# Modulated block with gated recurrences, chunked attention and a routed expert layer

A Trainium2 kernel in raw Bass, and a series of changes to it. Each change is traced through the code, then its result is given.

One SBUF tensor, `arena`, is cut into fixed views by `at`, and views of different phases share bytes; hand-placed semaphores are the only ordering between the engines. A loop over eight heads runs the recurrence and attention branches, then a projection forms the residual `x1`, the normalised `xn`, the router logits and the expert order. The expert stage runs seven units, then a loop of `n_pairs` two-expert items, then a last item of four experts. SP streams `w1`, `w3` and `w2` tiles of 4096 floats through an eight-slot ring and calls `free` before it reuses a place, while PE multiplies, ACT applies Silu and copies PSUM out, and DVE builds one-hots and gates. Per-item counters carry an offset of one, so `this(u)` is u + 2 and `last(u)` is u + 1; counters with two steps per item use `this(u, d)` = 2u + d + 3.

## The inputs

The reference program's inputs, by name, type and shape:

~~~text
x: float32 [1, 256, 1024]
c: float32 [1, 1024]
ctx: float32 [1, 256, 1024]
c_ctx: float32 [1024]
w_mod: float32 [1, 1024, 6144]
b_mod: float32 [1, 6144]
norm1_g: float32 [1, 1024]
w_in: float32 [1, 1024, 9216]
conv_w: float32 [1, 4, 1024]
conv_b: float32 [1, 1024]
lru_wa: float32 [1, 2, 8, 128, 128]
lru_ba: float32 [1, 2, 1024]
lru_wx: float32 [1, 2, 8, 128, 128]
lru_bx: float32 [1, 2, 1024]
lru_lam: float32 [1, 2, 1024]
hg_lb: float32 [2, 1024]
hg_norm_g: float32 [1, 1024]
w_proj_a: float32 [1, 1024, 1024]
w_proj_b: float32 [1, 1024, 1024]
w_out: float32 [1, 1024, 1024]
norm2_g: float32 [1, 1024]
w_rg: float32 [1, 1024, 4]
b_rg: float32 [1, 4]
w_re: float32 [1, 1024, 32]
b_re: float32 [1, 32]
w1: float32 [1, 32, 1024, 512]
w3: float32 [1, 32, 1024, 512]
w2: float32 [1, 32, 512, 1024]
final_g: float32 [1024]
~~~

## The kernel

This version passes the check below. Parts that the changes do not touch are left out, as marked.

~~~python
import concourse.bass as bass
from concourse import mybir
from contextlib import ExitStack
D = 1024
P = 128
KT = D // P
T = 256
GW = 64
ROWS = T // GW
HEADS = 8
CH = 32
NCH = T // CH
MID = CH // 2
EPS = 1e-6
NE = 32
NG = 4
EPG = NE // NG
F = 512
SLOTS = 64
NARROW = 32
FIXED = 4
TOP = 4
UNITS = [(e, 2) for e in range(0, FIXED, 2)] + [(c0, 4) for c0 in range(FIXED, NE - TOP - 4, 4)]
NU = len(UNITS)
C_LAST = NE - TOP - 4
C_ITEM = NE - TOP
N_EXTRA = 16
COLS = NE + N_EXTRA + 2
BIG = 1e30
BLK = {"a": 0, "ay": 1, "q": 2, "ff": 3, "fb": 4, "v": 5, "og": 6, "ga": 7, "gb": 8}
ORDER = ["a", "q", "ay", "ff", "fb", "v", "og", "ga", "gb"]
SHARED = {"ay": "q", "ga": "og"}
V_CW, V_CB, V_BA, V_BX, V_LAM, V_LB, V_HG, V_N1, V_N2 = 0, 4, 5, 7, 9, 11, 13, 14, 15
V_NSP, V_PSP, V_LBV, V_OML = 16, 18, 20, 21
NV = 22
SLOT = 4096
PRO_ORDER = (0, 2, 1, 3)
A_WBLK = 0
A_WLRU = 9 * 1024
A_WMOD = A_WLRU + 512
A_PRO = 7680
A_R = A_WMOD + 4096
A_YA = 6 * SLOT
A_CS = A_YA - 256
A_YB = A_YA + 2048
A_GA = A_YB + 2048
A_GB = A_GA + 2048
A_HT = A_GB + 2048
EDGE = 6
TU = T + 2
A_MG = A_HT + KT * (EDGE + 2 * T)
A_T = A_MG + 2048
ARENA = A_T + 11784
RING = tuple(SLOT * i for i in (1, 2, 3, 4, 5, 6, 0, 7))
def build(nc, x, c, ctx_in, c_ctx, w_mod, b_mod, norm1_g, w_in, conv_w, conv_b, lru_wa, lru_ba, lru_wx, lru_bx,
          lru_lam, hg_lb, hg_norm_g, w_proj_a, w_proj_b, w_out, norm2_g, w_rg, b_rg, w_re, b_re,
          w1, w3, w2, final_g, out):
    f32 = mybir.dt.float32
    u32 = mybir.dt.uint32
    i32 = mybir.dt.int32
    ACT = mybir.ActivationFunctionType
    ALU = mybir.AluOpType
    AX = mybir.AxisListType
    with ExitStack() as es:
        arena = es.enter_context(nc.sbuf_tensor("arena", [P, ARENA], f32))
        def at(start, *shape):
            n = 1
            for s in shape:
                n *= s
            v = arena[:, start:start + n]
            if len(shape) == 2:
                v = v.rearrange("p (a b) -> p a b", a=shape[0])
            if len(shape) == 3:
                v = v.rearrange("p (a b c) -> p a b c", a=shape[0], b=shape[1])
            return v
        def sb(name, *shape, dt=f32):
            return es.enter_context(nc.sbuf_tensor(name, [P, *shape], dt))
        sems = {}
        def S(name):
            if name not in sems:
                sems[name] = es.enter_context(nc.semaphore(name))
            return sems[name]
        ident = sb("ident", P)
        head_tab = sb("head_tab", 5 * P)
        mean_w = head_tab[:, 4 * P:]
        ones = sb("ones", T)
        resets = head_tab[:, 0:T]
        causal = [head_tab[:, T + P * d:T + P * d + P] for d in range(2)]
        before = sb("before", P)
        slot_no = sb("slot_no", SLOTS)
        prows = at(A_T + 5120, 2, P)
        par = sb("par", NV, HEADS)
        par2 = sb("par2", 64)
        quad = sb("quad", 2)
        modA = sb("modA", 16, 2)
        modB = sb("modB", 32)
        aff1 = sb("aff1", 2, KT)
        aff2 = sb("aff2", KT)
        ssq = sb("ssq", 4)
        rstd = sb("rstd", 4)
        hp = sb("hp", NV)
        etot = sb("etot", 2, NCH)
        w_rt = sb("w_rt", KT, NG + NE)
        b_rt = sb("b_rt", NG + NE)
        spt = sb("spt", 5, 16)
        ids_i = sb("ids_i", COLS, dt=i32)
        n_i = sb("n_i", 1, dt=i32)
        eps_t = sb("eps_t", 1)
        sd = sb("sd", 2)
        zeros = sb("zeros", NCH)
        cw = sb("cw", 2, NE)
        octet = sb("octet", 8)
        bank = [es.enter_context(nc.psum_tensor(f"bank{i}", [P, 512], f32)) for i in range(8)]
        PJ = [bank[0], bank[1]]
        GT = [bank[2], bank[3]]
        TB, KB, AB, OB = bank[4:8]
        h_ct = at(A_HT, KT, EDGE + 2 * T)
        wblk = {n: at(A_WBLK + 1024 * i, KT, P) for i, n in enumerate(ORDER)}
        wlru = at(A_WLRU, 4, P)
# ... lines 120 to 123 left out
        merged = at(A_MG, KT, T)
        tok = at(A_T, 4, D)
        junk = at(A_YA, 4, D)
        o = A_T
        a_pad = at(o, T + 3)
        a_edge = at(o + T + 4, EDGE + 4)
# ... lines 130 to 157 left out
        wp = [[at(2048 * b + 1024 * j, KT, P) for j in range(2)] for b in range(2)]
        wo = at(A_T, KT, D)
        xr = at(A_HT, 2, D)
        x1 = at(A_HT + 2048, 2, D)
        gate1, gate2, fin_g = (at(A_T + 8192 + 1024 * j, D) for j in range(3))
        spread = at(A_T + 11264, 240)
        turned = at(A_T + 11504, KT, 2 * 8)
        diag = at(A_HT + 3072, KT, P)
        w_sh = at(A_HT + 3072, KT, NG + NE)
        m1 = [at(A_HT + 2048 + 512 * b, T) for b in range(2)]
        m2 = [at(A_HT + 2048 + 512 * b + 256, T) for b in range(2)]
        junk2 = at(A_GB, 2, D)
        xn = at(A_MG, 2, D)
        x1T = at(A_GA, KT, T)
        o = A_T + SLOT
        xg = at(o, KT, P)
        o += 1024
        hot = at(o, 2, P)
        o += 256
        hotw = at(o, 2, P)
        o += 256
        sh = at(o, F)
        o += 512
        ct = at(o, 2, P)
        lg = at(o, 2, NG + NE)
        rt_g = at(o + 72, 2, 4, NG)
        rcol = at(o + 104, 16, 2)
        o += 256
        gm = at(o, F)
        order = at(o, NE - FIXED, NE)
        o += 512
        gT = at(o, 4, P)
        o += 512
        ys = at(o, 2, F)
        table = at(o, NE, NE)
        rt = at(o, 12, 2, NE)
        o += 1024
        rank = at(o, 2, NE)
        o += 2 * NE
        rk, ck = (at(o + 2 * COLS * i, 2, COLS) for i in range(2))
        o += 4 * COLS
        cnt, key, pos, cap, over, start, end, lift = (at(o + NE * i, NE) for i in range(8))
        o += 8 * NE
        ids_f = at(o, COLS)
        o += COLS
        n_f = at(o, 10)
        o += 10
        mod_pk = at(o, 2, KT)
        o += 2 * KT
        assert o <= A_T + 9216
        picked = at(A_T + 11264, N_EXTRA, NE)
        table2 = head_tab[:, 0:N_EXTRA * NE].rearrange("p (a b) -> p a b", a=N_EXTRA)
        dev = at(A_T + 11264, 2, P)
        ring = [at(o, SLOT) for o in RING]
        KINDS = ("w1", "w3", "w2")
        LOADS = [(u, k, b) for u, (_, n) in enumerate(UNITS) for k in KINDS for b in range(n)]
        PLACE = {load: i % len(RING) for i, load in enumerate(LOADS)}
        LOOP, LAST = NU, NU + 1
        n_loop = [(len(LOADS) + i) % len(RING) for i in range(6)]
        n_last = [(len(LOADS) + 6 + i) % len(RING) for i in range(len(RING) - 6)]
        n_last = (2 * (n_last + n_loop))[:12]
        PLACE.update({(LOOP, k, b): n_loop[2 * i + b] for i, k in enumerate(KINDS) for b in range(2)})
        PLACE.update({(LAST, k, b): n_last[4 * i + b] for i, k in enumerate(KINDS) for b in range(4)})
        def wslot(kind, b, u):
            return ring[PLACE[u, kind, b]]
        def wtile(kind, b, u):
            return wslot(kind, b, u).rearrange("p (k n) -> p k n", n=D if kind == "w2" else F)
        def arrived(u):
            return 16 * sum(UNITS[v][1] for v in range(u % 2, u + 1, 2))
        def per_expert(v, n):
            return v.rearrange("p t (e s) -> p t e s", e=n)
        ACC = [[bank[0], bank[1]], [bank[2], bank[3]]]
        UX, VY, CY, GX = bank[4:8]
# ... lines 231 to 237 left out
        wpa_v, wpb_v, wo_v = (w[0].rearrange("(k p) n -> p k n", p=P) for w in (w_proj_a, w_proj_b, w_out))
        w1_v, w3_v, w2_v = (w[0].rearrange("e (p k) n -> e p (k n)", p=P) for w in (w1, w3, w2))
        rows = [(conv_w[0], 4), (conv_b, 1), (lru_ba[0], 2), (lru_bx[0], 2), (lru_lam[0], 2), (hg_lb, 2),
                (hg_norm_g, 1), (norm1_g, 1), (norm2_g, 1)]
        def this(h, d=None):
            return h + 2 if d is None else 2 * h + d + 3
        def last(h, d=None):
            return h + 1 if d is None else 2 * h + d + 1
        def chunks(v):
            return v.rearrange("p (c s) -> p c s", s=CH)
        def per_chunk(v):
            return v.unsqueeze(2).to_broadcast([P, v.shape[1], CH])
        HEAD_SEMS = ("a_mm q_mm ff_mm fb_mm v_mm og_mm gb_mm mod_mm rms_mm a_out sq_out ay_out ff_out fb_out "
                     "v_out og_out ga_out gb_out osq_out orms_out hp_out conv_out qs_out ya_out mod_out modr_out on_out "
                     "yb_out").split()
        DIR_SEMS = ("kdt_mm att_mm inter_mm rg_out "
                     " ig_out tz_out ln_out aa_out exps_out ec_out e4_out e1_out kdT_out sqrt_out g_out lc_out w_out prod_k prod_q att_out fac_out lv_out q0_out scan_out iu_out b_out kdc_out qe3_out ra_mm ix_mm").split()
        MOE_SEMS = "m1 m3 mtc mtg hotc sh gm ctc gtc hw".split()
        EXP_SEMS = "my mx ysc xgc mc".split()
        block = es.enter_context(nc.Block())
        @block.sync
        def _(sp):
# ... lines 260 to 312 left out
                sp.dma_start(xr[:, t, :], x_cm[32 * t:32 * t + 32]).then_inc(S("xr_in"), 16)
            sp.dma_start(fin_g, final_g[None, :].to_broadcast([P, D])).then_inc(S("xr_in"), 16)
            src = {"w1": w1_v, "w3": w3_v, "w2": w2_v}
            def free(u, kind):
                if kind == "w2":
                    sp.wait_ge(S("my"), this(u, 1))
                else:
                    sp.wait_ge(S({"w1": "m1", "w3": "m3"}[kind]), this(u))
            def chosen(column):
                return sp.value_load(ids_i[0:1, column], min_val=0, max_val=NE - 1)
            for n, (at_u, k, b) in enumerate(LOADS):
                c0, wide = UNITS[at_u]
                if n == 5:
                    sp.wait_ge(S("proj_mm1"), KT // 2)
                if n == 7:
                    sp.wait_ge(S("rt_mm"), 1)
                    sp.wait_ge(S("ssq_out"), 8)
                if k == "w1" and b == 0:
                    if c0 == FIXED:
                        sp.wait_ge(S("ids_ready"), 1)
                    experts = [c0 + i if c0 < FIXED else chosen(slice(c0 + i, c0 + i + 1)) for i in range(wide)]
                if n >= len(RING):
                    free(*LOADS[n - len(RING)][:2])
                sp.dma_start(wslot(k, b, at_u), src[k][experts[b]]).then_inc(S(f"in_{k}_{at_u % 2}"), 16)
            sp.wait_ge(S("items_ready"), 1)
            n_pairs = sp.value_load(n_i[0:1, 0:1], min_val=TOP // 2, max_val=(TOP + N_EXTRA) // 2)
            with sp.Fori(0, n_pairs) as p:
                experts = [chosen(bass.ds(p * 2 + (C_ITEM + b), 1)) for b in range(2)]
                for k, freed in zip(KINDS, ("w3", "w3", "w2")):
                    free(p + (NU - 1), freed)
                    for b in range(2):
                        sp.dma_start(wslot(k, b, LOOP), src[k][experts[b]]).then_inc(S(f"in_{k}_0"), 16)
            experts = [chosen(slice(C_LAST + b, C_LAST + b + 1)) for b in range(4)]
            taken = {place: k for (u, k, b), place in PLACE.items() if u == LOOP}
            for k in KINDS:
                for half in range(2 if k == "w2" else 1):
                    for b in range(4):
                        place = PLACE[LAST, k, b]
                        if half == 0 and place in taken:
                            free(n_pairs + (NU - 1), taken[place])
                        elif half == 0 and k == "w2":
                            free(n_pairs + NU, "w1")
                        if half == 0:
                            taken.pop(place, None)
                        if k == "w2":
                            part = slice(2 * D * half, 2 * D * half + 2 * D)
                            sp.dma_start(wslot(k, b, LAST)[:, part], src[k][experts[b]][:, part]).then_inc(
# ... lines 360 to 368 left out
        def _(pool):
            for const in (ident, resets, causal[0], causal[1], before, ones):
                i = pool.memset(const[:], 1.0)
            i.then_inc(S("consts"), 1)
            pool.wait_ge(S("consts"), 1)
            def keep(v, base, pattern, per_partition, op=ALU.is_ge):
                return pool.affine_select(out=v, in_=v, compare_op=op, fill=0.0, base=base, pattern=pattern,
                                          channel_multiplier=per_partition)
            keep(ident[:], 0, [[1, P]], -1, ALU.is_equal).then_inc(S("ident_set"), 1)
            pool.memset(mean_w[:], 1.0 / P)
            pool.memset(resets[:, 0:T:CH], 0.0)
            keep(before[:], -1, [[1, P]], -1)
            keep(causal[0][:], 0, [[1, P]], -1)
            keep(causal[1][:], 0, [[-1, P]], 1).then_inc(S("consts"), 1)
            pool.iota(slot_no[:], pattern=[[1, SLOTS]], base=0, channel_multiplier=0,
                      allow_small_or_imprecise_dtypes=True).then_inc(S("consts"), 1)
# ... lines 385 to 401 left out
                def gates(d):
                    pool.wait_ge(S("ig_out"), this(h, d))
                    pool.wait_ge(S("conv_out"), this(h))
                    pool.tensor_tensor(ig[d], ig[d], u, ALU.mult).then_inc(S("iu_out"), 1)
# ... lines 406 to 414 left out
                def inputs(d):
                    pool.wait_ge(S("sqrt_out"), this(h, d))
                    pool.wait_ge(S("iu_out"), this(h, d))
                    pool.tensor_tensor(tz[d], tz[d], ig[d], ALU.mult).then_inc(S("b_out"), 1)
# ... lines 419 to 431 left out
        def _(pe):
            mm = pe.matmul
            LATE = 2
            def down_k(dst, w, rhs, first=0, end=KT):
                for k in range(first, end):
                    i = mm(dst, w(k), rhs(k), start=k == 0, stop=k == KT - 1)
                return i
# ... lines 439 to 442 left out
            def turn_tokens(first, end):
                for k in range(first, end):
# ... lines 445 to 450 left out
                    i.then_inc(S("tok_T"), 1)
            def mod_rows(dst, w):
                for k in range(KT):
                    r = 32 * (k % 4)
                    i = mm(dst[r:r + 32, :], csil[:, k].rearrange("p s r -> p (s r)"), w[:, k, :],
                           start=k < 4, stop=k >= 4)
                return i
            def mod_sums(dst, picks, rows_):
                n = picks.shape[1]
                for m in range(4):
                    i = mm(dst[:, n * m:n * m + n], rows_[:, P * m:P * m + P], picks, start=True, stop=True)
                return i
            def pro_rows(n):
                i = PRO_ORDER[n]
                pe.wait_ge(S(f"pro_in{i}"), 16)
                mod_rows(bank[2 + n], wpro[i]).then_inc(S("pro_rows"), 1)
            def pro_sums(n):
                i = PRO_ORDER[n]
                pe.wait_ge(S("pro_part"), n + 1)
                return mod_sums(bank[6 + n // 2][:, 8 * i:8 * i + 8], quad[:], wpro[i][:, 0, :])
# ... lines 471 to 486 left out
            with pe.Fori(0, HEADS) as h:
# ... lines 488 to 490 left out
                W = lambda n: (lambda k: wblk[n][:, k, :])
                def loaded(n, times=1):
                    pe.wait_ge(S("in_" + n), (h + 1) * (16 * times))
# ... lines 494 to 504 left out
                def decayed_keys_T(d):
                    pe.wait_ge(S("kdc_out"), this(h, d))
                    pe.wait_ge(S("kdT_out"), last(h, d))
                    for t in range(2):
                        i = pe.transpose((TB, KB)[d][:, P * t:P * t + P], ec[d][:, P * t:P * t + P], ident[:])
                    i.then_inc(S("kdt_mm"), 1)
# ... lines 511 to 591 left out
                pe.wait_ge(S("att_out"), this(h, 1))
                mm(AB[:, 0:T], mean_w[:], osq, start=True, stop=True).then_inc(S("rms_mm"), 1)
            pe.wait_ge(S("ya_out"), this(HEADS - 1))
            pe.wait_ge(S("ga_out"), this(HEADS - 1))
# ... lines 596 to 626 left out
            def w_out_half(t, hf):
                for k in range(KT):
                    if (t, hf) == (0, 0) and k >= KT - 2:
                        pe.wait_ge(S(f"merged_out{k % 2}"), KT // 2)
                    i = mm(bank[(4, 0)[t] + hf][:], merged[:, k, P * t:P * t + P],
                           wo[:, k, 512 * hf:512 * hf + 512], start=k == 0, stop=k == KT - 1)
                i.then_inc(S("wo_mm"), 1)
            def turn_x1(t):
                for hf in range(2):
# ... lines 636 to 642 left out
            def logits(t):
                return down_k(bank[5][:, 64 * t:64 * t + NG + NE], lambda k: x1T[:, k, P * t:P * t + P],
                              lambda k: w_rt[:, k, :])
# ... lines 646 to 673 left out
            def gather(half):
                for k in range(4):
                    kt = 4 * half + k
                    for t in range(2):
                        i = mm((GX if half else UX)[:, P * k:P * k + P], xn[:, t, P * kt:P * kt + P],
                               hot[:, t, :], start=t == 0, stop=t == 1)
                i.then_inc(S("mx"), 1)
# ... lines 681 to 689 left out
            def down(acc, hf, u, n, rows_=range(F // P)):
                w = P // n
                for f in rows_:
                    for b in range(n):
                        i = mm(acc[w * b:w * b + w, :], gT[:, f, w * b:w * b + w],
                               wtile("w2", b, u)[:, f, 512 * hf:512 * hf + 512], start=f == 0, stop=f == F // P - 1)
                return i
# ... lines 697 to 705 left out
            def add_x1():
                pe.wait_ge(S("dev_out"), 1)
                for t in range(2):
                    for hf in range(2):
                        mm(ACC[t][hf][:], dev[:, t, :], by_row(xn[:, t, :])[:, 64 * hf:64 * hf + 64, :], start=False,
                           stop=False, skip_group_check=True)
            def ups(u, q, g, n, loaded):
                pe.wait_ge(S("in_w1_" + loaded[0]), loaded[1])
                up(UX, "w1", u, n, g).then_inc(S("m1"), 1)
                if u > 0:
                    combine(q - 1, u - 1)
                if u == 3:
                    add_x1()
                pe.wait_ge(S("in_w3_" + loaded[0]), loaded[1])
                up(VY, "w3", u, n).then_inc(S("m3"), 1)
                pe.wait_ge(S("hw"), this(q))
                for t in range(2):
                    i = pe.transpose(CY[:, P * t:P * t + P], hotw[:, t, :], ident[:])
                i.then_inc(S("mtc"), 1)
                pe.wait_ge(S("gm"), this(q))
                for f in range(F // P):
                    i = pe.transpose(GX[:, P * f:P * f + P], gm[:, P * f:P * f + P], ident[:])
# ... lines 728 to 738 left out
            pe.wait_ge(S("hotc"), 2)
            pe.wait_ge(S("xn_out"), 2)
            for half in range(2):
                gather(half)
# ... lines 743 to 765 left out
        def _(act):
            A = act.activation
# ... lines 768 to 774 left out
            for t in range(4):
                act.wait_ge(S("x_in" if t < 2 else "ctx_in"), 32)
                A(junk[:, t, :], tok[:, t, :], ACT.Square, accum_out=ssq[:, t:t + 1]).then_inc(S("ssq_out"), 1)
            act.wait_ge(S("ms_out"), 1)
            A(rstd[:], rstd[:], ACT.Sqrt).then_inc(S("rms_out"), 1)
            act.wait_ge(S("par_copy"), 1)
            for k in range(2):
# ... lines 782 to 786 left out
            def rows_part(n):
                act.wait_ge(S("pro_rows"), n + 1 + n // 2)
                A(wpro[PRO_ORDER[n]][:, 0, :], bank[2 + n][:], ACT.Copy).then_inc(S("pro_part"), 1)
            def tokens_out(first, end):
                for k in range(first, end):
                    act.wait_ge(S("tok_T"), k + 1)
                    A(h_ct[:, k, EDGE:], PJ[k % 2][:], ACT.Copy).then_inc(S("tok_copy"), 1)
            def modulate(step, first, end):
                act.wait_ge(S("aff1_out"), step)
                act.wait_ge(S("tok_copy"), KT)
                for k in range(first, end):
                    for s in range(2):
                        i = A(h_ct[:, k, EDGE + T * s:EDGE + T * s + T], h_ct[:, k, EDGE + T * s:EDGE + T * s + T],
                              ACT.Identity, scale=aff1[:, s, k:k + 1], bias=modA[:, k, s:s + 1])
                return i
# ... lines 802 to 810 left out
            with act.Fori(0, HEADS) as h:
                def col(v):
                    return hp[:, v:v + 1]
# ... lines 814 to 823 left out
                def forget(d, bank_, mm_sem, out_sem):
                    act.wait_ge(S(mm_sem), this(h))
                    act.wait_ge(S("ln_out"), last(h, d))
                    act.wait_ge(S("g_out"), last(h, d))
                    A(gg[d], bank_[:], ACT.Sigmoid).then_inc(S(out_sem), 1)
# ... lines 829 to 839 left out
                def logs(d):
                    act.wait_ge(S("g_out"), this(h, d))
                    act.wait_ge(S("lc_out"), last(h, d))
                    A(lf[d], gg[d], ACT.Ln).then_inc(S("ln_out"), 1)
# ... lines 844 to 869 left out
                def keys_out(d):
                    act.wait_ge(S("kdt_mm"), this(h, d))
                    act.wait_ge(S("att_mm"), last(h, d))
                    A(kdT[d].rearrange("p a b -> p (a b)"), (TB, KB)[d][:, 0:T], ACT.Copy).then_inc(S("kdT_out"), 1)
# ... lines 874 to 879 left out
                for d in range(2):
                    act.wait_ge(S("w_out"), this(h, d))
                    A(tz[d], tz[d], ACT.Sqrt, scale=2.0).then_inc(S("sqrt_out"), 1)
                act.wait_ge(S("inter_mm"), this(h, 1))
                act.wait_ge(S("rms_mm"), last(h))
                A(osq, OB[:, 0:T], ACT.Square).then_inc(S("osq_out"), 1)
                act.wait_ge(S("rms_mm"), this(h))
                act.wait_ge(S("on_out"), last(h))
                A(orr, AB[:, 0:T], ACT.Sqrt, bias=eps_t[:, 0:1]).then_inc(S("orms_out"), 1)
                act.wait_ge(S("gb_mm"), this(h))
                A(s_gb[:, h, :], PJ[0][:, 0:T], ACT.Sigmoid).then_inc(S("gb_out"), 1)
            def square(t, hf):
                act.wait_ge(S("x1_out"), 2 * t + hf + 1)
                s = slice(512 * hf, 512 * hf + 512)
                A(junk2[:, t, s], x1[:, t, s], ACT.Square, accum_out=ssq[:, 2 * hf + t:2 * hf + t + 1]).then_inc(S("ssq_out"), 1)
            def x1T_copy(t, hf):
                act.wait_ge(S("x1_T"), 2 * t + hf + 1)
                A(x1T[:, 4 * hf:4 * hf + 4, P * t:P * t + P],
                  bank[(6, 2)[t] + hf][:].rearrange("p (k n) -> p k n", k=4), ACT.Copy).then_inc(S("x1T_out"), 1)
# ... lines 899 to 905 left out
            act.wait_ge(S("ms_out"), 2)
            A(sd[:], rstd[:, 0:2], ACT.Sqrt).then_inc(S("rms_out"), 1)
            act.wait_ge(S("rstd_out"), 1)
            act.wait_ge(S("wo_mm"), 4)
            for t in range(2):
                A(xn[:, t, :].rearrange("q (k p) -> q p k", p=P), x1[:, t, :].rearrange("q (p k) -> q p k", p=P),
                  ACT.Identity, scale=rstd[:, t:t + 1]).then_inc(S("xn_out"), 1)
            for n in range(2):
                act.wait_ge(S("rt_sub"), n + 1)
# ... lines 915 to 919 left out
            def xg_out(half, g):
                act.wait_ge(S("mx"), this(g, half))
                for k in range(4):
                    kt = 4 * half + k
                    i = A(xg[:, kt, :], (GX if half else UX)[:, P * k:P * k + P], ACT.Identity,
                          scale=mod_pk[:, 1, kt:kt + 1], bias=mod_pk[:, 0, kt:kt + 1])
                i.then_inc(S("xgc"), 1)
            for half in range(2):
                xg_out(half, 0)
            def hidden(q, more=True):
                act.wait_ge(S("m1"), this(q))
                act.wait_ge(S("gm"), last(q))
                A(sh, UX[:], ACT.Silu).then_inc(S("sh"), 1)
                act.wait_ge(S("mtc"), this(q))
                act.wait_ge(S("mc"), last(q, 1))
                A(ct.rearrange("p a b -> p (a b)"), CY[:, 0:2 * P], ACT.Copy).then_inc(S("ctc"), 1)
                act.wait_ge(S("mtg"), this(q))
                act.wait_ge(S("my"), last(q, 1))
                A(gT.rearrange("p a b -> p (a b)"), GX[:], ACT.Copy).then_inc(S("gtc"), 1)
                if more:
                    act.wait_ge(S("m3"), this(q))
                    xg_out(0, q + 1)
                    xg_out(1, q + 1)
            for q in range(NU):
                hidden(q)
            act.wait_ge(S("items_ready"), 1)
            n_pairs = act.value_load(n_i[0:1, 0:1], min_val=TOP // 2, max_val=(TOP + N_EXTRA) // 2)
            with act.Fori(0, n_pairs) as p:
                hidden(p + NU)
            q = n_pairs + NU
            for half in range(2):
                xg_out(half, q + 1)
            hidden(q, False)
            A(hp[:, 0:1], eps_t[:, 0:1], ACT.Sqrt)
            flat = xg.rearrange("p a b -> p (a b)")
            spare = [flat[:, 0:F], flat[:, F:], sh, gm]
            for hf in range(2):
                for t in range(2):
                    act.wait_ge(S("sum_mm"), 2 * hf + t + 1)
                    A(spare[2 * hf + t], ACC[t][hf][:], ACT.Square,
                      accum_out=ssq[:, 2 * hf + t:2 * hf + t + 1]).then_inc(S("ssq_out"), 1)
            act.wait_ge(S("ms_out"), 3)
            A(sd[:], rstd[:, 0:2], ACT.Sqrt).then_inc(S("rms_out"), 1)
            for hf in range(2):
                s = slice(512 * hf, 512 * hf + 512)
                act.wait_ge(S("y_out"), hf + 3)
                act.dma_start(out_cm[32:64, :, s], xn[:, 1, s]).then_inc(S("stored"), 16)
        @block.vector
        def _(dve):
            cp, tt, ts, stt = dve.tensor_copy, dve.tensor_tensor, dve.tensor_scalar, dve.scalar_tensor_tensor
            class Chain:
                def __init__(self, name, base=0, per=None):
                    self.sem, self.base, self.n, self.per = S(name), base, 0, per
                def __call__(self, ins):
                    self.n += 1
                    ins.then_inc(self.sem, 1)
                    dve.wait_ge(self.sem, self.base + self.n)
            serial = Chain("serial_step")
            link = serial
            dve.memset(zeros[:], 0.0)
            link(dve.memset(eps_t[:], EPS))
            dve.wait_ge(S("ident_set"), 1)
            for n in range(2):
                dve.tensor_reduce(quad[:, n:n + 1], ident[:, 16 * n:P:32], AX.X, ALU.add)
            dve.wait_ge(S("par_T"), 1)
            cp(par[:, 0:16, :].rearrange("p a b -> p (a b)"), bank[7][:, 0:P])
# ... lines 986 to 991 left out
            dve.wait_ge(S("ssq_out"), 4)
            ts(rstd[:], ssq[:], 1.0 / D, EPS, ALU.mult, ALU.add).then_inc(S("ms_out"), 1)
            dve.wait_ge(S("rms_out"), 1)
            link(dve.reciprocal(rstd[:], rstd[:]))
# ... lines 996 to 1043 left out
            N_STEP = 20
            with dve.Fori(0, HEADS) as h:
                link = Chain("head_step", h * N_STEP)
                def col(v):
                    return hp[:, v:v + 1]
                dve.wait_ge(S("aa_out"), last(h, 1))
                dve.wait_ge(S("yb_out"), last(h))
                cp(hp[:], par[:, :, h]).then_inc(S("hp_out"), 1)
                dve.wait_ge(S("hp_out"), this(h))
                dve.wait_ge(S("a_out"), this(h))
# ... lines 1054 to 1084 left out
                def forget(d):
                    dve.wait_ge(S(("ff_out", "fb_out")[d]), this(h))
                    dve.wait_ge(S("prod_q"), last(h, d))
                    dve.wait_ge(S("kdc_out"), last(h, d))
                    link(ts(gg[d], gg[d], col(V_OML), col(V_LBV), ALU.mult, ALU.add))
                    ts(kk[d], gg[d], -1.0, 1.0, ALU.mult, ALU.add).then_inc(S("g_out"), 1)
# ... lines 1091 to 1108 left out
                def ratios(d):
                    dve.wait_ge(S("tz_out"), this(h, d))
                    link(ts(rc[d], tz[d], 1.0, None, ALU.add))
                    link(dve.reciprocal(rc[d], rc[d]))
                    tt(tz[d], tz[d], rc[d], ALU.mult).then_inc(S("w_out"), 1)
                def prods(d):
                    dve.wait_ge(S("e4_out"), this(h, d))
                    tt(e4[d], e4[d], kk[d][:, 0:T], ALU.mult).then_inc(S("prod_k"), 1)
                    dve.wait_ge(S("e1_out"), this(h, d))
                    dve.wait_ge(S("qs_out"), this(h))
                    tt(e2[d], e2[d], kk[d][:, 0:T], ALU.mult)
                    tt(e1[d], e1[d], qs, ALU.mult).then_inc(S("prod_q"), 1)
                def scans(d):
                    dve.wait_ge(S("b_out"), this(h, d))
                    dve.wait_ge(S("aa_out"), this(h, d))
                    dve.wait_ge(S("ya_out"), last(h))
                    seq = slice(0, T) if d == 0 else slice(T - 1, None, -1)
                    dve.tensor_tensor_scan(hs[d][:, seq], aa[d][:, seq], tz[d][:, seq], tz[d][:, T + d:T + d + 1],
                                           ALU.mult, ALU.add).then_inc(S("scan_out"), 1)
# ... lines 1128 to 1154 left out
                def evacuate(d):
                    dve.wait_ge(S("zero_set"), 1)
                    dve.wait_ge(S("att_mm"), this(h, d))
                    dve.wait_ge(S("inter_mm"), last(h, d))
                    dve.copy_predicated(att[d], causal[d][:].bitcast(u32).unsqueeze(1).to_broadcast([P, 2, P]),
                                        AB[:, 0:256].rearrange("p (a b) -> p a b", a=2))
                    cp(far[d].rearrange("p a b -> p (a b)"), AB[:, 256:512]).then_inc(S("att_out"), 1)
# ... lines 1162 to 1201 left out
            def diagonal(c0):
                tt(diag, ident[:].unsqueeze(1).to_broadcast([P, KT, P]),
                   modB[:, c0:c0 + KT].unsqueeze(2).to_broadcast([P, KT, P]), ALU.mult).then_inc(S("diag_out"), 1)
            def rows_out(row, v):
                dve.wait_ge(S("gate_mm"), v + 1)
                for hf in range(2):
                    i = cp(row[:, 512 * hf:512 * hf + 512], bank[6 + hf][:])
                i.then_inc(S("gate_rows"), 1)
# ... lines 1210 to 1236 left out
            for t in range(2):
# ... lines 1238 to 1240 left out
                for hf in range(2):
                    dve.wait_ge(S("wo_mm"), 2 * t + hf + 1)
                    s = slice(512 * hf, 512 * hf + 512)
                    link(tt(x1[:, t, s], bank[(4, 0)[t] + hf][:], gate1[:, s], ALU.mult))
# ... lines 1245 to 1258 left out
            R = lambda j: rcol[:, j, :]
# ... lines 1260 to 1263 left out
            link(tt(rt_g[:, :, 0, :], lgg, bc(R(0), NG), ALU.is_equal))
            def first_of(eq, dst, cum):
                for t in range(2):
                    i = dve.tensor_tensor_scan(cum[:, t, :], ones[:, 0:eq[:, t, :].shape[-1]], eq[:, t, :], 0.0,
                                               ALU.mult, ALU.add)
                link(i)
                link(stt(dst, cum, 1.0, eq, ALU.is_equal, ALU.mult))
            first_of(rt_g[:, :, 0, :], rt_g[:, :, 3, :], rt_g[:, :, 2, :])
            link(ts(rt_g[:, :, 0, :], rt_g[:, :, 3, :], 1.0, BIG, ALU.subtract, ALU.mult))
            for t in range(2):
                i = tt(rt[:, 0, t, :].rearrange("p (g e) -> p g e", g=NG),
                       lg[:, t, NG:].rearrange("p (g e) -> p g e", g=NG),
                       rt_g[:, t, 0, :].unsqueeze(2).to_broadcast([P, NG, EPG]), ALU.add)
            link(i)
            link(dve.tensor_reduce(R(3), rt[:, 0], AX.X, ALU.max))
            link(tt(rt[:, 1], rt[:, 0], bc(R(3), NE), ALU.is_equal))
            first_of(rt[:, 1], rt[:, 3], rt[:, 2])
            link(stt(rt[:, 4], rt[:, 3], -3 * BIG, rt[:, 0], ALU.mult, ALU.add))
            link(dve.tensor_reduce(R(4), rt[:, 4], AX.X, ALU.max))
            link(tt(rt[:, 5], rt[:, 4], bc(R(4), NE), ALU.is_equal))
            tt(R(6), R(4), R(3), ALU.subtract).then_inc(S("rt_sub"), 1)
            first_of(rt[:, 5], rt[:, 7], rt[:, 6])
            tt(rt[:, 8], rt[:, 3], rt[:, 7], ALU.add).then_inc(S("sel_out"), 1)
            dve.wait_ge(S("sel_out"), 1)
            dve.wait_ge(S("rank_mm"), 1)
            link(stt(rt[:, 11], bank[0][:, 0:2 * NE].rearrange("p (t n) -> p t n", t=2), 1.0, rt[:, 8],
                     ALU.add, ALU.mult))
            ts(rank, rt[:, 11], 1.0, None, ALU.subtract)
            link(ts(rk[:, :, 0:FIXED], rt[:, 11, :, 0:FIXED], 1.0, None, ALU.subtract))
            def one_hots(c0, n, g):
                w = P // n
                dve.wait_ge(S("mx"), last(g, 1))
                for e in range(n):
                    i = tt(per_expert(hot, n)[:, :, e, :], slot_no[:, 0:w].unsqueeze(1).to_broadcast([P, 2, w]),
                           rk[:, :, bass.ds(c0 + e, 1)].to_broadcast([P, 2, w]), ALU.is_equal)
                i.then_inc(S("hotc"), 1)
            def weighted(c0, n, q, g=None):
                w = P // n
                dve.wait_ge(S("hotc"), (q if g is None else g) + 2)
                dve.wait_ge(S("mtc"), last(q))
                for e in range(n):
                    i = tt(per_expert(hotw, n)[:, :, e, :], per_expert(hot, n)[:, :, e, :],
                           ck[:, :, bass.ds(c0 + e, 1)].to_broadcast([P, 2, w]), ALU.mult)
                i.then_inc(S("hw"), 1)
            def gated(q):
                dve.wait_ge(S("m3"), this(q))
                dve.wait_ge(S("sh"), this(q))
                dve.wait_ge(S("mtg"), last(q))
                in_fours = lambda v: v.rearrange("s (p f) -> s p f", f=F // P)
                tt(by_row(gm), in_fours(sh), in_fours(VY[:]), ALU.mult).then_inc(S("gm"), 1)
            def rows_y(q):
                dve.wait_ge(S("mc"), last(q, 1))
                for hf in range(2):
                    dve.wait_ge(S("my"), this(q, hf))
                    tt(ys[:, hf, :], (CY if hf else VY)[:], gate2[:, 512 * hf:512 * hf + 512], ALU.mult).then_inc(S("ysc"), 1)
            e_no = slot_no[:, 0:NE]
            along = lambda v, n: v.unsqueeze(1).to_broadcast([P, n, v.shape[1]])
            down_ = lambda v, n: v.unsqueeze(2).to_broadcast([P, v.shape[1], n])
            def sums(dst, hits, v):
                n = hits.shape[1]
                terms = table2 if n == N_EXTRA else table[:, 0:n, :]
                link(tt(terms, hits, along(v, n), ALU.mult))
                return dve.tensor_reduce(dst, terms, AX.X, ALU.add)
            one_hots(0, 2, 0)
            dve.wait_ge(S("rt_exp"), 2)
            link(dve.tensor_reduce(R(1), rt_g[:, :, 1, :], AX.X, ALU.add))
            link(dve.reciprocal(R(2), R(1)))
            link(ts(R(7), R(6), 1.0, None, ALU.add))
            link(dve.reciprocal(R(7), R(7)))
            link(tt(R(8), R(7), R(2), ALU.mult))
            link(tt(R(9), R(8), R(6), ALU.mult))
            link(tt(rt[:, 9], rt[:, 3], bc(R(8), NE), ALU.mult))
            link(tt(rt[:, 10], rt[:, 7], bc(R(9), NE), ALU.mult))
            link(tt(cw[:], rt[:, 9], rt[:, 10], ALU.add))
            dve.memset(rk[:, :, COLS - 2:], -1.0)
            dve.memset(ck[:, :, COLS - 2:], 0.0)
            dve.memset(ids_f, 0.0)
            cp(ck[:, :, 0:FIXED], cw[:, :, 0:FIXED])
# ... lines 1342 to 1344 left out
            link(stt(key[:, FIXED:], cnt[:, FIXED:], float(NE), e_no[:, FIXED:], ALU.mult, ALU.subtract))
            link(tt(table, along(key, NE), down_(key, NE), ALU.is_gt))
            link(dve.tensor_reduce(pos, table, AX.X, ALU.add))
            n_quad = NE - FIXED - TOP
            tt(order[:, 0:n_quad, :], along(pos, n_quad), down_(slot_no[:, FIXED + TOP:NE], NE), ALU.is_equal)
            link(tt(order[:, n_quad:, :], along(pos, TOP), down_(slot_no[:, FIXED:FIXED + TOP], NE), ALU.is_equal))
            link(sums(ids_f[:, FIXED:NE], order, e_no))
            cp(ids_i[:, 0:NE], ids_f[:, 0:NE]).then_inc(S("ids_ready"), 1)
            weighted(0, 2, 0)
            dve.wait_ge(S("hw"), this(0))
            one_hots(2, 2, 1)
            for src_, dst in ((rank, rk), (cw[:], ck)):
                for t in range(2):
                    link(sums(dst[:, t, FIXED:NE], order, src_[:, t, :]))
            gated(0)
            rows_y(0)
            weighted(2, 2, 1)
            dve.wait_ge(S("hw"), this(1))
            one_hots(FIXED, 4, 2)
            extra = slot_no[:, TOP:TOP + N_EXTRA]
            link(ts(cap, pos, float(FIXED + TOP), float(SLOTS - NARROW), ALU.is_lt, ALU.mult))
            link(ts(cap, cap, float(NARROW), None, ALU.add))
            link(tt(key, cnt, cap, ALU.subtract))
            link(ts(over, key, 0.0, None, ALU.is_gt))
            for m in range(1, T // SLOTS):
                link(stt(over, key, float(SLOTS * m), over, ALU.is_gt, ALU.add))
            link(dve.tensor_tensor_scan(end, ones[:, 0:NE], over, float(TOP), ALU.mult, ALU.add))
            link(tt(start, end, over, ALU.subtract))
            link(stt(lift, start, float(SLOTS), cap, ALU.mult, ALU.subtract))
            tt(table2, along(start, N_EXTRA), down_(extra, NE), ALU.is_le)
            link(tt(picked, along(end, N_EXTRA), down_(extra, NE), ALU.is_gt))
            link(tt(picked, picked, table2, ALU.mult))
            gated(1)
            rows_y(1)
            weighted(FIXED, 4, 2)
            dve.wait_ge(S("hw"), this(2))
            one_hots(FIXED + 4, 4, 3)
            link(sums(ids_f[:, NE:NE + N_EXTRA], picked, e_no))
            for t in range(2):
                link(tt(key, rank[:, t, :], lift, ALU.add))
                link(sums(rk[:, t, NE:NE + N_EXTRA], picked, key))
                link(stt(rk[:, t, NE:NE + N_EXTRA], extra, -float(SLOTS), rk[:, t, NE:NE + N_EXTRA], ALU.mult, ALU.add))
                link(sums(ck[:, t, NE:NE + N_EXTRA], picked, cw[:, t, :]))
            link(tt(n_f[:, 0:8], end[:, NE - 1:NE].to_broadcast([P, 8]), slot_no[:, TOP:TOP + N_EXTRA:2], ALU.is_gt))
            link(dve.tensor_reduce(n_f[:, 8:9], n_f[:, 0:8], AX.X, ALU.add))
            link(ts(n_f[:, 9:10], n_f[:, 8:9], float(TOP // 2), None, ALU.add))
            cp(n_i[:], n_f[:, 9:10])
# ... lines 1392 to 1405 left out
            dve.wait_ge(S("items_ready"), 1)
            n_pairs = dve.value_load(n_i[0:1, 0:1], min_val=TOP // 2, max_val=(TOP + N_EXTRA) // 2)
            with dve.Fori(0, n_pairs) as p:
                q = p + NU
# ... lines 1410 to 1419 left out
            dve.wait_ge(S("ssq_out"), 12)
            link(tt(rstd[:, 0:2], ssq[:, 0:2], ssq[:, 2:4], ALU.add))
            ts(rstd[:, 0:2], rstd[:, 0:2], 1.0 / D, EPS, ALU.mult, ALU.add).then_inc(S("ms_out"), 1)
            dve.wait_ge(S("rms_out"), 3)
            link(dve.reciprocal(rstd[:, 0:2], sd[:]))
            dve.wait_ge(S("xr_in"), 48)
            for t in range(2):
                for hf in range(2):
                    s = slice(512 * hf, 512 * hf + 512)
                    stt(xn[:, t, s], ACC[t][hf][:], rstd[:, t:t + 1], fin_g[:, s], ALU.mult, ALU.mult).then_inc(S("y_out"), 1)
_INS = ['x', 'c', 'ctx', 'c_ctx', 'w_mod', 'b_mod', 'norm1_g', 'w_in', 'conv_w', 'conv_b', 'lru_wa', 'lru_ba',
        'lru_wx', 'lru_bx', 'lru_lam', 'hg_lb', 'hg_norm_g', 'w_proj_a', 'w_proj_b', 'w_out', 'norm2_g', 'w_rg',
        'b_rg', 'w_re', 'b_re', 'w1', 'w3', 'w2', 'final_g']
def kernel(**inputs):
# ... lines 1434 to 1438 left out
    for name in _INS:
        a = np.ascontiguousarray(inputs[name])
        arrays[f"in_{name}"] = a
        args.append(nc.dram_tensor(f"in_{name}", a.shape, mybir.dt.from_np(a.dtype), kind="ExternalInput").ap())
    out = nc.dram_tensor("out_0", (1, T, D), mybir.dt.float32, kind="ExternalOutput").ap()
# ... lines 1444 to 1447 left out
~~~

## The check

Each version is built for the chip and then run in the instruction-level simulator with its race detector on. The run must end, and the outputs must be finite and agree with the reference within bounds. A version can fail by a data race (a PSUM bank conflict among them), a semaphore race, a deadlock, NaN or inf, wrong values, a read of memory that it has not written, or a refusal by the build. The simulator fills memory that was never written with NaN and refuses most reads of bytes that still belong to an earlier tile.

## Change 1, to the kernel above

~~~diff
--- before.py
+++ after.py
@@ -51,7 +51,7 @@
 A_MG = A_HT + KT * (EDGE + 2 * T)
 A_T = A_MG + 2048
 ARENA = A_T + 11784
-RING = tuple(SLOT * i for i in (1, 2, 3, 4, 5, 6, 0, 7))
+RING = tuple(SLOT * i for i in (1, 2, 3, 4, 5, 6, 0)) + (A_T, 7 * SLOT, A_HT)
 def build(nc, x, c, ctx_in, c_ctx, w_mod, b_mod, norm1_g, w_in, conv_w, conv_b, lru_wa, lru_ba, lru_wx, lru_bx,
           lru_lam, hg_lb, hg_norm_g, w_proj_a, w_proj_b, w_out, norm2_g, w_rg, b_rg, w_re, b_re,
           w1, w3, w2, final_g, out):
@@ -325,8 +325,12 @@
                 if n == 5:
                     sp.wait_ge(S("proj_mm1"), KT // 2)
                 if n == 7:
+                    sp.wait_ge(S("wo_mm"), 4)
+                if n == 8:
                     sp.wait_ge(S("rt_mm"), 1)
                     sp.wait_ge(S("ssq_out"), 8)
+                if n == 9:
+                    sp.wait_ge(S("xn_out"), 2)
                 if k == "w1" and b == 0:
                     if c0 == FIXED:
                         sp.wait_ge(S("ids_ready"), 1)
~~~

The weight ring grows from eight slots to ten by adding regions at `A_T` and `A_HT`, and the first loads into the late slots get their own waits. Two things are to be checked: whether `wo_mm` at 4 and `xn_out` at 2 cover every earlier use of the bytes at `A_T` and `A_HT`, and whether the recomputed `n_loop` and `n_last` places match the `free` waits before them.

`wo` runs 8192 floats from `A_T`, and the four `w_out_half` calls each put `wo_mm` on their last matmul. The Trainium skill ("TensorE: Matmul & The Clock Gate") states that matmuls complete in program order, so 4 covers every read of `wo`. The slot ends at `A_T + SLOT`, where `xg` starts. From `A_HT`, `xr` and `x1` fill exactly 4096 floats, short of `xn` at `A_MG`. The squares of `x1` are covered by `ssq_out` at 8 before load 8, and the two Identity reads of `x1` raise `xn_out` to 2. Both regions are released.

With 72 loads, `n_loop` is 2 to 7. Unit 6 (loads 60 to 71) left `w1` in 0 to 3, `w3` in 4 to 7, `w2` in 8, 9, 0, 1. The loop's `w1` takes 2 and 3 behind `m3`, which follows those `w1` matmuls; `w3` takes 4, 5 behind the same count, and `w2` takes 6, 7 after it and behind `my`. From the second pass on, these places hold the previous item's `w1`, `w3` and `w2`, which the same `m3` and `my` waits cover. `LAST` puts `w1` in 8, 9, 0, 1, released by the loop's `my` wait. Its `w3` takes 2 to 5 and its `w2` 6, 7 through `taken`, then 8, 9 behind its own `m1`.

Verdict: it passes the check.

Result: the version passed the check.

## Change 2, to the kernel above

~~~diff
--- before.py
+++ after.py
@@ -81,11 +81,10 @@
                 sems[name] = es.enter_context(nc.semaphore(name))
             return sems[name]
         ident = sb("ident", P)
-        head_tab = sb("head_tab", 5 * P)
-        mean_w = head_tab[:, 4 * P:]
+        mean_w = sb("mean_w", P)
         ones = sb("ones", T)
-        resets = head_tab[:, 0:T]
-        causal = [head_tab[:, T + P * d:T + P * d + P] for d in range(2)]
+        resets = sb("resets", T)
+        causal = [sb("causal_f", P), sb("causal_b", P)]
         before = sb("before", P)
         slot_no = sb("slot_no", SLOTS)
         prows = at(A_T + 5120, 2, P)
@@ -206,7 +205,6 @@
         o += 2 * KT
         assert o <= A_T + 9216
         picked = at(A_T + 11264, N_EXTRA, NE)
-        table2 = head_tab[:, 0:N_EXTRA * NE].rearrange("p (a b) -> p a b", a=N_EXTRA)
         dev = at(A_T + 11264, 2, P)
         ring = [at(o, SLOT) for o in RING]
         KINDS = ("w1", "w3", "w2")
@@ -950,13 +948,11 @@
             for half in range(2):
                 xg_out(half, q + 1)
             hidden(q, False)
-            A(hp[:, 0:1], eps_t[:, 0:1], ACT.Sqrt)
-            flat = xg.rearrange("p a b -> p (a b)")
-            spare = [flat[:, 0:F], flat[:, F:], sh, gm]
+            A(ssq[:, 0:1], eps_t[:, 0:1], ACT.Sqrt)
             for hf in range(2):
                 for t in range(2):
                     act.wait_ge(S("sum_mm"), 2 * hf + t + 1)
-                    A(spare[2 * hf + t], ACC[t][hf][:], ACT.Square,
+                    A(junk2[:, t, 512 * hf:512 * hf + 512], ACC[t][hf][:], ACT.Square,
                       accum_out=ssq[:, 2 * hf + t:2 * hf + t + 1]).then_inc(S("ssq_out"), 1)
             act.wait_ge(S("ms_out"), 3)
             A(sd[:], rstd[:, 0:2], ACT.Sqrt).then_inc(S("rms_out"), 1)
@@ -1321,9 +1317,8 @@
             down_ = lambda v, n: v.unsqueeze(2).to_broadcast([P, v.shape[1], n])
             def sums(dst, hits, v):
                 n = hits.shape[1]
-                terms = table2 if n == N_EXTRA else table[:, 0:n, :]
-                link(tt(terms, hits, along(v, n), ALU.mult))
-                return dve.tensor_reduce(dst, terms, AX.X, ALU.add)
+                link(tt(table[:, 0:n, :], hits, along(v, n), ALU.mult))
+                return dve.tensor_reduce(dst, table[:, 0:n, :], AX.X, ALU.add)
             one_hots(0, 2, 0)
             dve.wait_ge(S("rt_exp"), 2)
             link(dve.tensor_reduce(R(1), rt_g[:, :, 1, :], AX.X, ALU.add))
@@ -1371,9 +1366,9 @@
             link(dve.tensor_tensor_scan(end, ones[:, 0:NE], over, float(TOP), ALU.mult, ALU.add))
             link(tt(start, end, over, ALU.subtract))
             link(stt(lift, start, float(SLOTS), cap, ALU.mult, ALU.subtract))
-            tt(table2, along(start, N_EXTRA), down_(extra, NE), ALU.is_le)
+            tt(table[:, 0:N_EXTRA, :], along(start, N_EXTRA), down_(extra, NE), ALU.is_le)
             link(tt(picked, along(end, N_EXTRA), down_(extra, NE), ALU.is_gt))
-            link(tt(picked, picked, table2, ALU.mult))
+            link(tt(picked, picked, table[:, 0:N_EXTRA, :], ALU.mult))
             gated(1)
             rows_y(1)
             weighted(FIXED, 4, 2)
~~~

The change splits `head_tab` into separate tensors, replaces `table2` with the first rows of `table`, and sends the final Square and dummy Sqrt outputs to `junk2` and `ssq`. Two things are to be checked: whether `junk2` covers only `w2` columns already read when `sum_mm` is reached, and whether no live `ys` data shares bytes with `table` when its first `N_EXTRA` rows are written.

`n_last` ends 6, 7, 0, 1, so the last item's `w2` tile b = 1 sits in place 7, and `junk2` is that slot's second half: rows f = 2 and 3. The Square for (hf, t) writes row 2 + t in the columns of hf. `ACC[t][hf]` is complete only after `ys` for hf, which `rows_y` forms behind `my`, so those columns have been read. This place holds.

`ys` and `table` start at the same `o`, and 16 rows of 32 floats are exactly `ys[:, 0, :]`. `rows_y(0)` fills `ys` for the `combine` that `ups` issues in unit 1, after the `w1` matmuls. Between `rows_y(0)` and the `is_le` write DVE waits on its own counters, on `mtc` at 2 (unit 0's transposes) and on `mx` at 6 (gathers of units 0 and 1, which feed `xg` for those `w1` matmuls). All precede the combine. `mc` at 4, which releases `ys`, is awaited only later, in `rows_y(1)`. DVE may overwrite `ys` while PE reads it.

The Sqrt and the first `accum_out` also both write `ssq[:, 0:1]` unordered, but only after the last item.

Verdict: it fails with a data race.

Result: the version failed with a data race.

~~~text
RaceCondition: Single-core race (core 0)
WRITE(arena) without proper synchronization with prior op READ(arena) which is PE instruction #1515, but this WRITE is only synchronized with PE instructions through #1497.
Prior Instruction I-1584 :  PE Matmult out=[dt.float32@bank2_set:[[512, 128], [1, 512]]] in=[dt.float32@arena_set+46384:[[50744, 128], [1, 512]], dt.float32@arena_set+45232:[[50744, 128], [1, 128]]] start_tensor_calc=True stop_tensor_calc=False tile_size=(128, 128) tile_position=(0, 0) 
Current Instruction I-3729 : DVE TensorTensor wait:S[serial_step]>=83 out=[dt.float32@arena_set+46384:[[50744, 128], [1, 512]]] in=[dt.float32@arena_set+47832:[[50744, 128], [0, 16], [1, 32]], dt.float32@slot_no_set+4:[[64, 128], [1, 16], [0, 32]]] op=AluOpType.is_le 
~~~

## Change 3, on top of change 1

~~~diff
--- before.py
+++ after.py
@@ -342,7 +342,7 @@
             n_pairs = sp.value_load(n_i[0:1, 0:1], min_val=TOP // 2, max_val=(TOP + N_EXTRA) // 2)
             with sp.Fori(0, n_pairs) as p:
                 experts = [chosen(bass.ds(p * 2 + (C_ITEM + b), 1)) for b in range(2)]
-                for k, freed in zip(KINDS, ("w3", "w3", "w2")):
+                for k, freed in zip(KINDS, ("w1", "w3", "w2")):
                     free(p + (NU - 1), freed)
                     for b in range(2):
                         sp.dma_start(wslot(k, b, LOOP), src[k][experts[b]]).then_inc(S(f"in_{k}_0"), 16)
@@ -960,7 +960,7 @@
             for hf in range(2):
                 for t in range(2):
                     act.wait_ge(S("sum_mm"), 2 * hf + t + 1)
-                    A(spare[2 * hf + t], ACC[t][hf][:], ACT.Square,
+                    A(junk2[:, t, 512 * hf:512 * hf + 512], ACC[t][hf][:], ACT.Square,
                       accum_out=ssq[:, 2 * hf + t:2 * hf + t + 1]).then_inc(S("ssq_out"), 1)
             act.wait_ge(S("ms_out"), 3)
             A(sd[:], rstd[:, 0:2], ACT.Sqrt).then_inc(S("rms_out"), 1)
~~~

The loop's `w1` loads now wait for the previous item's `w1` rather than its `w3`, and the final Square outputs go to `junk2` instead of `spare`. Two things are to be checked: whether the loop's `w1` places last held data whose reads `m1` covers, and whether `junk2` covers only ring bytes whose last `w2` reads are finished at each `sum_mm` count.

The ring has ten places and `LOADS` 72 entries, so the loop's `w1` takes places 2 and 3. Unit 6's `w1` loads are numbers 60 to 63, in places 0 to 3; its `w3` follows in 4 to 7 and its `w2` in 8, 9, 0, 1. Places 2 and 3 therefore still hold unit 6's `w1`, b = 2 and 3. `free(6, "w1")` waits for `m1` at 8, which sits on the last of the `w1` matmuls of unit 6, and TensorE completes matmuls in program order. On pass p the same places hold the previous pass's `w1`, and the wait is `m1` at p + 8. The place is released each time.

`junk2` is the second half of `7 * SLOT`, ring index 8. `n_last` is 8, 9, 0, 1, 2 to 9, so the final tile there is `w2`, b = 2, and `junk2[:, t, ...]` is its row f = 2 + t. The Square for hf writes only the columns of hf. `sum_mm` for `ACC[t][hf]` needs `ys` of hf, which DVE forms after `my` for hf; every `down` read of those columns is finished.

Verdict: it passes the check.

Result: the version passed the check.

## Change 4, on top of change 1

~~~diff
--- before.py
+++ after.py
@@ -51,7 +51,7 @@
 A_MG = A_HT + KT * (EDGE + 2 * T)
 A_T = A_MG + 2048
 ARENA = A_T + 11784
-RING = tuple(SLOT * i for i in (1, 2, 3, 4, 5, 6, 0)) + (A_T, 7 * SLOT, A_HT)
+RING = tuple(SLOT * i for i in (1, 2, 3, 4, 5, 6, 0, 7))
 def build(nc, x, c, ctx_in, c_ctx, w_mod, b_mod, norm1_g, w_in, conv_w, conv_b, lru_wa, lru_ba, lru_wx, lru_bx,
           lru_lam, hg_lb, hg_norm_g, w_proj_a, w_proj_b, w_out, norm2_g, w_rg, b_rg, w_re, b_re,
           w1, w3, w2, final_g, out):
~~~

The ring returns to eight slots, with slot 7 at index 7, while the waits written for the ten-slot ring stay as they are. Two things are to be checked: whether the waits ahead of load 7 cover the last uses of `x1T` and `junk2`, and whether the places recomputed for `LOOP` and `LAST` agree with the `free` calls that guard them.

Load 7 is unit 1's `w1`, b = 1, and with eight slots it lands at `7 * SLOT`, which equals `A_GA`: `x1T` fills the first 2048 floats and `junk2` the next 2048. Ahead of it SP has waited for `proj_mm1` at 4 and `wo_mm` at 4. The waits on `rt_mm` and `ssq_out` stand in front of load 8, which goes to place 0.

`wo_mm` reaches 4 with the last `w_out_half`. Only behind that count does DVE form the last part of `x1`; then `square(1, 1)` writes `junk2`, a DVE `cp` fills the last part of `x1T` and PE reads it in `logits`. These uses come after the latest event that load 7 awaits, so the DMA can replace `x1T` with expert weights before or during the logits matmuls.

`n_loop` is 0 to 5. Unit 6 left `w3` in 0 to 3 and `w2` in 4 to 7, so the loop's waits on `w3`, `w3`, `w2` match. `LAST` takes 6 and 7 behind the loop's `my`, and 0 to 5 through `taken`. These places agree; load 7 is the race.

Verdict: it fails with a data race.

Result: the version failed with a data race.

~~~text
RaceCondition: Single-core race (core 0)
WRITE(arena) without proper synchronization with prior op READ(arena) which is PE instruction #1375, but this WRITE is only synchronized with PE instructions through #1374. The current op is SDMA packets on HWDGE queue of SP (qSPDynamicHW) engines 0,1,2,3,4,5,6,7,8,9,10,11,12,13,14,15 (#152 on engine 0).
Prior Instruction I-1421 :  PE Matmult wait:S[x1T_out]>=2 out=[dt.float32@bank5_set:[[512, 128], [1, 36]]] in=[dt.float32@w_rt_set:[[288, 128], [1, 36]], dt.float32@arena_set+28672:[[50744, 128], [1, 128]]] start_tensor_calc=True stop_tensor_calc=False tile_size=(128, 128) tile_position=(0, 0) 
[cut]
~~~

## Change 5, to the kernel above

~~~diff
--- before.py
+++ after.py
@@ -338,7 +338,7 @@
             n_pairs = sp.value_load(n_i[0:1, 0:1], min_val=TOP // 2, max_val=(TOP + N_EXTRA) // 2)
             with sp.Fori(0, n_pairs) as p:
                 experts = [chosen(bass.ds(p * 2 + (C_ITEM + b), 1)) for b in range(2)]
-                for k, freed in zip(KINDS, ("w3", "w3", "w2")):
+                for k, freed in zip(KINDS, ("w1", "w3", "w2")):
                     free(p + (NU - 1), freed)
                     for b in range(2):
                         sp.dma_start(wslot(k, b, LOOP), src[k][experts[b]]).then_inc(S(f"in_{k}_0"), 16)
~~~

Inside the pair loop, the `w1` loads now wait for the previous item's `w1` to be free instead of its `w3`. Two things are to be checked: whether the places of the loop's `w1` hold, at the first pass, data whose last read `m1` covers, and whether later passes and the `LAST` loads still find their places released by the waits they make.

Eight slots and 72 loads give `n_loop` = 0 to 5, so the loop's `w1` takes places 0 and 1. Unit 6 is loads 60 to 71: `w1` in 4 to 7, `w3` in 0 to 3, then `w2` in 4 to 7. At the first pass, places 0 and 1 hold unit 6's `w3`, b = 0 and 1, and the wait is `free(6, "w1")`, `m1` at 8.

In `ups`, `m1` is raised by the `w1` matmuls. The `pe.wait_ge` on `in_w3_` and the `w3` matmuls come after it. `m1` at 8 thus shows neither that `in_w3_0` has reached `arrived(6)` = 224 nor that the tiles have been read. SP can issue the new `w1` load while the `w3` load into the same slot is still in flight; being on one queue does not order the writes of two DMAs to the same bytes.

On later passes places 0 and 1 hold the previous pass's `w1`, and `m1` at p + 8 covers its reads; `LAST` reaches them through `taken`, which maps both to `w1`. The first pass alone is unguarded, and it always runs, since `n_pairs` is at least 2.

Verdict: it fails with a data race.

Result: the version failed with a data race.

~~~text
RaceCondition: Single-core race (core 0)
WRITE(arena) without proper synchronization with prior op WRITE(arena) that updates in_w3_0 to 176, but this WRITE only waited on in_w3_0 >= 160. Both are SDMA packets (numbered per (queue, engine) ring, over the whole run, in the order their producers registered them): prior is packets on HWDGE queue of SP (qSPDynamicHW) engines 0,1,2,3,4,5,6,7,8,9,10,11,12,13,14,15 (#209 on engine 0); current is packets on HWDGE queue of SP (qSPDynamicHW) engines 0,1,2,3,4,5,6,7,8,9,10,11,12,13,14,15 (#217 on engine 0): same ring (engine 0), but no packet from #209 up to (not including) #217 carries DMB or W [cut]
[cut]
~~~

## Change 6, on top of change 1

~~~diff
--- before.py
+++ after.py
@@ -342,7 +342,7 @@
             n_pairs = sp.value_load(n_i[0:1, 0:1], min_val=TOP // 2, max_val=(TOP + N_EXTRA) // 2)
             with sp.Fori(0, n_pairs) as p:
                 experts = [chosen(bass.ds(p * 2 + (C_ITEM + b), 1)) for b in range(2)]
-                for k, freed in zip(KINDS, ("w3", "w3", "w2")):
+                for k, freed in zip(KINDS, ("w1", "w3", "w2")):
                     free(p + (NU - 1), freed)
                     for b in range(2):
                         sp.dma_start(wslot(k, b, LOOP), src[k][experts[b]]).then_inc(S(f"in_{k}_0"), 16)
~~~

With the ten-slot ring, the pair loop's `w1` loads now wait on the previous item's `w1` rather than its `w3`. Two things are to be checked: whether the last unit before the loop left only `w1` tiles in the places that the loop's `w1` takes, and whether `in_w1_0` cannot count a new load toward a wait meant for an earlier one.

72 % 10 is 2, so the loop's `w1` takes places 2 and 3, `w3` takes 4 and 5, `w2` takes 6 and 7. Unit 6, loads 60 to 71, put `w1` in 0 to 3, `w3` in 4 to 7 and `w2` in 8, 9, 0, 1. Of the `w1` places its `w2` overwrote 0 and 1 only, so 2 and 3 still hold `w1`, b = 2 and 3. `free(6, "w1")` waits for `m1` at 8, carried by unit 6's `w1` matmuls, which TensorE completes in program order. From the second pass on, 2 and 3 hold the preceding pass's `w1`, awaited by `m1` at p + 8. The loop's `w1` loads replace only `w1` tiles.

`in_w1_0` serves units 0, 2, 4 and 6, reaching 16 · (2 + 4 + 4 + 4) = 224, and each pass adds 32. In `ups` PE waits on `in_w1_` before the matmuls that raise `m1`, so when SP passes `m1` at p + 8, the `w1` loads of item p + 6 have all landed. One item's `w1` loads at a time are then outstanding on that semaphore, and an early increment cannot stand in for an older load.

Verdict: it passes the check.

Result: the version passed the check.

## Change 7, to the kernel above

~~~diff
--- before.py
+++ after.py
@@ -51,7 +51,7 @@
 A_MG = A_HT + KT * (EDGE + 2 * T)
 A_T = A_MG + 2048
 ARENA = A_T + 11784
-RING = tuple(SLOT * i for i in (1, 2, 3, 4, 5, 6, 0, 7))
+RING = tuple(SLOT * i for i in (1, 2, 3, 4, 5, 6, 0)) + (A_T, 7 * SLOT, A_HT)
 def build(nc, x, c, ctx_in, c_ctx, w_mod, b_mod, norm1_g, w_in, conv_w, conv_b, lru_wa, lru_ba, lru_wx, lru_bx,
           lru_lam, hg_lb, hg_norm_g, w_proj_a, w_proj_b, w_out, norm2_g, w_rg, b_rg, w_re, b_re,
           w1, w3, w2, final_g, out):
~~~

The ring grows to ten slots by adding regions at `A_T` and `A_HT`, with the waits ahead of loads 5 and 7 left unchanged. Two things are to be checked: whether the waits passed before load 7 cover the last reads of `wo` at `A_T`, and whether those passed before load 9 cover the last reads of `x1` at `A_HT`.

Load 7 goes to `A_T`, where `wo` was, after `rt_mm` at 1 and `ssq_out` at 8. Four of the eight counts are the token Squares; the other four come from `square(t, hf)`, each behind `x1_out`. DVE forms the parts of `x1` behind `wo_mm` at 1 to 4, so eight counts imply that all four `w_out_half` calls are finished. The reads of `wo` are covered.

Load 9, unit 1's `w3` with b = 1, goes to `A_HT`. Its 4096 floats are `xr` and then `x1`, 2048 each. No wait stands in front of loads 8 and 9: `free` starts at n = 10, so SP carries no later count than those awaited at load 7. On ACT the two Identity calls read `x1[:, t, :]` into `xn` with `scale=rstd[:, t:t + 1]`, behind `ms_out` at 2 and `rstd_out`. That scale is computed from the sums which `ssq_out` counts, so both calls come after the eighth count. `logits` uses `x1T` and `w_rt`, not `xn`, so `rt_mm` does not follow them either. `xn_out` is not awaited, and the DMA may overwrite `x1` while ACT still has to read its second row.

Verdict: it fails with a data race.

Result: the version failed with a data race.

~~~text
RaceCondition: Single-core race (core 0)
WRITE(arena) without proper synchronization with prior op READ(arena) which is Activation instruction #351, but this WRITE is only synchronized with Activation instructions through #348. The current op is SDMA packets on HWDGE queue of SP (qSPDynamicHW) engines 0,1,2,3,4,5,6,7,8,9,10,11,12,13,14,15 (#154 on engine 0).
Prior Instruction I-2837 : ACT Activation out=[dt.float32@arena_set+37936:[[50744, 128], [1, 128], [128, 8]]] in=[dt.float32@arena_set+35840:[[50744, 128], [1, 1024]], 0, dt.float32@rstd_set+1:[[4, 128], [1, 1]], 0] func=ActivationFunctionType.Identity  update:S[xn_out]++1
[cut]
~~~

## Change 8, on top of change 3

~~~diff
--- before.py
+++ after.py
@@ -954,9 +954,7 @@
             for half in range(2):
                 xg_out(half, q + 1)
             hidden(q, False)
-            A(hp[:, 0:1], eps_t[:, 0:1], ACT.Sqrt)
-            flat = xg.rearrange("p a b -> p (a b)")
-            spare = [flat[:, 0:F], flat[:, F:], sh, gm]
+            A(ssq[:, 0:1], eps_t[:, 0:1], ACT.Sqrt)
             for hf in range(2):
                 for t in range(2):
                     act.wait_ge(S("sum_mm"), 2 * hf + t + 1)
~~~

The dummy Sqrt after the last `hidden` call now writes `ssq[:, 0:1]` instead of `hp[:, 0:1]`, and the definitions of `flat` and `spare` are removed. Two things are to be checked: whether the earlier contents of `ssq[:, 0:1]` are no longer needed and the later `accum_out` write to it is ordered after the Sqrt, and whether nothing that remains refers to `flat` or `spare`.

Column 0 of `ssq` held a sum for the second normalisation. ACT waited for `ms_out` at 2 and scaled `xn` with the result long before the expert units, so the old contents are dead. The dummy Sqrt now writes that column and carries no `then_inc`. The next ACT instruction is the Square for hf = 0, t = 0, whose `accum_out=ssq[:, 2 * hf + t:2 * hf + t + 1]` is column 0 again.

Between them stands only `act.wait_ge(S("sum_mm"), 1)`. PE raises `sum_mm`, and what PE has learned of ACT ends at the `gtc` of `hidden(q, False)`, the copy into `gT` just before the Sqrt. No counter reports the Sqrt, so no wait can order the second write after it. The Trainium skill ("PSUM — Partial Sum Buffer") calls ScalarE's queue a strict FIFO, which orders issue and states no completion. Two writes to one column are unordered, a data race.

The Squares write `junk2` in the version it starts from, so removing `flat` and `spare` leaves no dangling name. That place holds.

Verdict: it fails with a data race.

Result: the version failed with a data race.

~~~text
RaceCondition: Single-core race (core 0)
WRITE(ssq) without proper synchronization with prior op WRITE(ssq) which is Activation instruction #473, but this WRITE is only synchronized with Activation instructions through #472.
Prior Instruction I-3085 : ACT Activation out=[dt.float32@ssq_set:[[4, 128], [1, 1]]] in=[dt.float32@eps_t_set:[[1, 128], [1, 1]], 0, 1, 0] func=ActivationFunctionType.Sqrt 
Current Instruction I-3087 : ACT Activation wait:S[sum_mm]>=1 out=[dt.float32@arena_set+30720:[[50744, 128], [1, 512]], dt.float32@ssq_set:[[4, 128], [1, 1]]] in=[dt.float32@bank0_set:[[512, 128], [1, 512]], 0, 1, 0] func=ActivationFunctionType.Square  update:S[ssq_out]++1
~~~

## Change 9, to the kernel above

~~~diff
--- before.py
+++ after.py
@@ -950,13 +950,11 @@
             for half in range(2):
                 xg_out(half, q + 1)
             hidden(q, False)
-            A(hp[:, 0:1], eps_t[:, 0:1], ACT.Sqrt)
-            flat = xg.rearrange("p a b -> p (a b)")
-            spare = [flat[:, 0:F], flat[:, F:], sh, gm]
+            A(ssq[:, 0:1], eps_t[:, 0:1], ACT.Sqrt)
             for hf in range(2):
                 for t in range(2):
                     act.wait_ge(S("sum_mm"), 2 * hf + t + 1)
-                    A(spare[2 * hf + t], ACC[t][hf][:], ACT.Square,
+                    A(junk2[:, t, 512 * hf:512 * hf + 512], ACC[t][hf][:], ACT.Square,
                       accum_out=ssq[:, 2 * hf + t:2 * hf + t + 1]).then_inc(S("ssq_out"), 1)
             act.wait_ge(S("ms_out"), 3)
             A(sd[:], rstd[:, 0:2], ACT.Sqrt).then_inc(S("rms_out"), 1)
~~~

The final Square outputs go to `junk2` instead of `spare`, and the dummy Sqrt before them writes `ssq[:, 0:1]` instead of `hp[:, 0:1]`. Two things are to be checked: whether `junk2` covers only `w2` bytes in the ring that are fully read at each `sum_mm` count, and whether the Sqrt value in `ssq[:, 0:1]` is replaced by `accum_out` before the vector engine reads it.

In the eight-slot ring `junk2` is the second half of `7 * SLOT`, place 7. `n_last` ends 6, 7, 0, 1, so the tile last loaded there is `w2`, b = 1, and `junk2[:, t, ...]` is its row f = 2 + t. The Square for hf touches the columns of hf. `ACC[t][hf]` is finished only after `ys` of hf, formed behind `my`, by which point `down` has read those columns for every row. This place holds.

The Sqrt into `ssq[:, 0:1]` has no `then_inc`, and the Square that follows it, hf = 0 and t = 0, puts `accum_out` in the same column. Its single wait is `sum_mm` at 1, a PE count that stands behind ACT's `gtc` from `hidden(q, False)`, one instruction ahead of the Sqrt. Nothing waits for the Sqrt itself.

DVE reads `ssq` at `ssq_out` 12, which counts the four Squares and not the Sqrt. Column 0 therefore receives two ACT writes with no order between them beyond issue, and a sum replaced by the square root of `EPS` would spoil the final normalisation. That is a data race.

Verdict: it fails with a data race.

Result: the version failed with a data race.

~~~text
RaceCondition: Single-core race (core 0)
WRITE(ssq) without proper synchronization with prior op WRITE(ssq) which is Activation instruction #473, but this WRITE is only synchronized with Activation instructions through #472.
Prior Instruction I-3087 : ACT Activation out=[dt.float32@ssq_set:[[4, 128], [1, 1]]] in=[dt.float32@eps_t_set:[[1, 128], [1, 1]], 0, 1, 0] func=ActivationFunctionType.Sqrt 
Current Instruction I-3089 : ACT Activation wait:S[sum_mm]>=1 out=[dt.float32@arena_set+30720:[[50744, 128], [1, 512]], dt.float32@ssq_set:[[4, 128], [1, 1]]] in=[dt.float32@bank0_set:[[512, 128], [1, 512]], 0, 1, 0] func=ActivationFunctionType.Square  update:S[ssq_out]++1
~~~
